# A change to a kernel

A Trainium2 kernel in raw Bass for eight cores. Each change is traced through the code before it is run; then its result is given, and at the end why.

## The inputs

From the reference program:

~~~python
D_MODEL = 1024
BATCH = 4
SEQ = 4096
DEPTH = 1
DEC_BATCH = 128
DEC_SEQ = 4
PAST_LEN = 16384
D_MIX = D_MODEL
D_ATTN = D_MIX // 2
D_GMLP = D_MIX - D_ATTN
HEAD_DIM = 64
N_HEADS = D_ATTN // HEAD_DIM
N_KV = 2
GQA = N_HEADS // N_KV
WINDOW = 128
ROPE_THETA = 10000.0
CHUNK = 128
G_DIM = 64
G_HEADS = D_GMLP // G_DIM
D_FF = 2816
EPS = 1e-6
Q_W = N_HEADS * HEAD_DIM
KV_W = N_KV * HEAD_DIM
D_IN = Q_W + 2 * KV_W + 2 * D_GMLP
def setup_inputs(seed: int = 0) -> dict:
    key = jax.random.key(seed)
    ks = jax.random.split(key, 24)
    f32 = jnp.float32
    w_buf = min(WINDOW, PAST_LEN)
    def nrm(k, shape, scale):
        return jax.random.normal(k, shape, f32) * scale
    def gain(k, shape):
        return 1.0 + 0.02 * jax.random.normal(k, shape, f32)
    return {
        "x_prompt": nrm(ks[0], (BATCH, SEQ, D_MODEL), 1.0),
        "x_sample": nrm(ks[1], (DEC_BATCH, DEC_SEQ, D_MODEL), 1.0),
        "cache_k_win": nrm(ks[2], (DEPTH, DEC_BATCH, w_buf, N_KV, HEAD_DIM), 1.0),
        "cache_v_win": nrm(ks[3], (DEPTH, DEC_BATCH, w_buf, N_KV, HEAD_DIM), 1.0),
        "norm_ffn1": gain(ks[4], (DEPTH, D_MODEL)),
        "ffn1_gate": nrm(ks[5], (DEPTH, D_MODEL, D_FF), D_MODEL ** -0.5),
        "ffn1_up": nrm(ks[6], (DEPTH, D_MODEL, D_FF), D_MODEL ** -0.5),
        "ffn1_down": nrm(ks[7], (DEPTH, D_FF, D_MODEL), D_FF ** -0.5),
        "norm_mix": gain(ks[8], (DEPTH, D_MODEL)),
        "w_in": nrm(ks[9], (DEPTH, D_MODEL, D_IN), D_MODEL ** -0.5),
        "attn_sinks": nrm(ks[10], (DEPTH, N_HEADS), 0.5),
        "gmlp_v_norm": gain(ks[11], (DEPTH, D_GMLP)),
        "gmlp_w_s": nrm(ks[12], (DEPTH, G_HEADS, CHUNK, CHUNK), CHUNK ** -0.5),
        "gmlp_b_s": gain(ks[13], (DEPTH, G_HEADS, CHUNK)),
        "norm_attn_out": gain(ks[14], (DEPTH, D_ATTN)),
        "norm_gmlp_out": gain(ks[15], (DEPTH, D_GMLP)),
        "w_out": nrm(ks[16], (DEPTH, D_MIX, D_MODEL), D_MIX ** -0.5),
        "norm_ffn2": gain(ks[17], (DEPTH, D_MODEL)),
        "ffn2_gate": nrm(ks[18], (DEPTH, D_MODEL, D_FF), D_MODEL ** -0.5),
        "ffn2_up": nrm(ks[19], (DEPTH, D_MODEL, D_FF), D_MODEL ** -0.5),
        "ffn2_down": nrm(ks[20], (DEPTH, D_FF, D_MODEL), D_FF ** -0.5),
        "norm_final": gain(ks[21], (D_MODEL,)),
    }
~~~

## The kernel

This version passes the check below. Parts that the changes do not touch are left out, as marked.

~~~python
# ... lines 1 to 4 stand in the diff
import concourse.mybir as mybir
from concourse.bass_utils import run_bass_kernel_spmd
F32 = mybir.dt.float32
BF16 = mybir.dt.bfloat16
AF = mybir.ActivationFunctionType
ALU = mybir.AluOpType
P = 128
NTILES = 18
LAST = NTILES - 1
GT = 6
TOK = GT * P
NX = 12
TS = 384
DM = 1024
# ... lines 19 to 24 left out
EPS = 1e-6
GELU_C0 = 0.7978845608028654
GELU_SQ = 0.044715 ** 0.5
Z_OFF = {"q": 0, "kv": 512, "u": 768, "gv": 1280}
# ... lines 29 to 38 left out
def slot_tiles(s):
    if s == 0:
        return list(range(2 * GT))
    return list(range(1, GT)) if SLOTS[s] == (1, 0) else list(range(GT))
# ... lines 43 to 49 left out
def tile_no(s, j):
    return GT * SLOTS[s][1] + j
def row_no(s, j):
    return GT + j if s == STAGED else tile_no(s, j) % NX
# ... lines 54 to 80 left out
def base(gt):
    return FIRST[MIX_SLOT[gt // GT]] + MIX_DELAY[gt // GT] + MIX_STEP * (gt % GT)
def stages(u):
    return [(gt, u - base(gt)) for gt in range(NTILES) if -2 <= u - base(gt) <= 20]
def make_preps():
    at, no = {}, {}
    for s in range(len(SLOTS)):
        tiles = slot_tiles(s)
        for i, j in enumerate(tiles):
            no[s, j] = len(no)
            if s == 0 and j >= GT:
# ... lines 92 to 100 left out
    return at, no
PREP_AT, PREP_NO = make_preps()
# ... lines 103 to 105 left out
FIN_AT = {}
for _u, _x in enumerate(UNITS):
    if _x[0] == "dn" and SLOTS[_x[1]][0] == 1 and _x[2] == 1 and _x[4] == 1:
        FIN_AT[_u] = (_x[1], _x[3])
FIN_NO = {k: i for i, k in enumerate(FIN_AT.values())}
# ... lines 111 to 121 left out
def preps(u):
    return PREPS_BY_UNIT.get(u, [])
def late(gt):
    return 3 if gt == LAST else 0
def make_ring():
    number, free = {}, []
    def take(kind, key, sem, count):
        number[kind, key] = len(free)
        free.append((sem, count))
    def take_prep(s, j):
        take("t", (s, j), "v_hT", PREP_NO[s, j] + 1)
    for j in range(3):
        take_prep(0, j)
    for u in range(NU):
        x = UNITS[u]
        if u == 1:
# ... lines 138 to 143 stand in the diff
            take("g", n, "v_gs", n + 1)
            take("u", n, "v_hid", n + 1)
        else:
            d = DN_NO[x[1:]]
            take("d", d, "v_dres", d + 1)
        for s, j in preps(u):
            take_prep(s, j)
    return number, free
RING_NO, RING_FREE = make_ring()
def make_squares():
    no = {}
    for j in range(GT):
        no["prep", 0, j] = len(no)
    for u in range(-1, NU + TAIL):
# ... lines 158 to 164 stand in the diff
            if st == 8 and gt > 0:
                no["gv", gt] = len(no)
            if st == 13 and gt > 0:
                no["yg", gt] = len(no)
            if st == 14 + late(gt) and gt > 0:
                no["ya", gt] = len(no)
    return no
SQ_NO = make_squares()
# ... lines 173 to 183 stand in the diff
    nc = bass.Bass("TRN2", target_bir_lowering=False)
    es = contextlib.ExitStack()
    def din(name, shape, dt=F32):
        return nc.dram_tensor(name, list(shape), dt, kind="ExternalInput").ap()
    def dout(name, shape, dt=F32):
        return nc.dram_tensor(name, list(shape), dt, kind="ExternalOutput").ap()
    def sb(name, shape, dt):
        return es.enter_context(nc.sbuf_tensor(name, list(shape), dt))
    xin = din("xin", [NTILES, P, DM])
# ... lines 193 to 201 left out
    wout_d = din("wout", [KC, P, DM])
    gfin_d = din("gfin", [P, DM])
# ... lines 204 to 214 left out
    aside_d = nc.dram_tensor("aside", [2 * GT, P, DM], F32, kind="Internal").ap()
    scr_d = nc.dram_tensor("scr", [P, 6176], BF16, kind="Internal").ap()
    yout = dout("yout", [NTILES - 1, P, DM])
# ... lines 218 to 223 left out
    xres = sb("xres", [P, NX, DM], F32)
# ... lines 225 to 230 left out
    xsp = [sb(f"xsp{i}", [P, DM], BF16) for i in range(2)]
    xsm = sb("xsm", [P, DM], BF16)
    hTm = sb("hTm", [P, KC, 128], BF16)
    junk = sb("junk", [P, DM], BF16)
    mhalf = sb("mhalf", [P, 1], F32)
    stat = sb("stat", [P, 32], F32)
    gfin = sb("gfins", [P, DM], F32)
# ... lines 238 to 259 left out
    ya = sb("ya", [P, 512], F32)
# ... lines 261 to 263 left out
    yg = sb("yg", [P, 512], F32)
# ... lines 265 to 267 left out
    S = {n: es.enter_context(nc.semaphore(n)) for n in SEM_NAMES}
    d_x = [es.enter_context(nc.semaphore(f"d_x{i}")) for i in range(NX)]
# ... lines 270 to 292 left out
    def w_out(kc, a, b):
        return wreg[:, 14336 + kc * DM + a: 14336 + kc * DM + b]
# ... lines 295 to 309 left out
    def pe_program(e):
        def ring_bank(kind, key):
            a = RING_NO[kind, key]
            if a >= 3:
                sem, count = RING_FREE[a - 3]
                e.wait_ge(S[sem], count)
            return a % 3
        def norm_transpose(s, j):
            n = PREP_NO[s, j]
            b = ring_bank("t", (s, j))
            e.wait_ge(S["v_xsp"], n + 1)
            for kc in range(KC):
                i = e.transpose(bank_bf(b)[:, kc * 128:(kc + 1) * 128], xsp[n % 2][:, kc * 128:(kc + 1) * 128], identb)
            i.then_inc(S["pe_nt"], 1)
        def gate_up(s, c, si):
# ... lines 325 to 328 left out
            if c == 0:
                e.wait_ge(S["v_hT"], PREP_NO[s, (st + w - 1) // P] + 1)
# ... lines 331 to 353 left out
        def mix_transpose(gt):
            e.wait_ge(S["a_xsm"], gt + 1)
            if gt == 0:
                e.wait_ge(S["a_ktc"], CACHE_PARTS)
            if gt >= 1:
                e.wait_ge(S["a_kT"], gt)
            if gt >= 2:
                e.wait_ge(S["a_qT"], gt - 1)
                if gt % GT == 0:
# ... lines 363 to 367 left out
            i.then_inc(S["pe_ntm"], 1)
# ... lines 369 to 373 left out
        def q_proj(gt):
            e.wait_ge(S["v_hTm"], gt + 1)
            e.wait_ge(S["d_win"], 128)
            if gt >= 2:
                e.wait_ge(S["v_u"], gt - 1)
            project(4, "q", 512, "pe_q")
        def kv_proj(gt):
            e.wait_ge(S["v_hTm"], gt + 1)
# ... lines 382 to 384 left out
            if gt == 1:
                e.wait_ge(S["v_ropeR"], 1)
            if gt >= 2:
                e.wait_ge(S["v_gv"], gt - 1)
            project(5, "kv", 256, "pe_kv")
        def u_proj(gt):
            e.wait_ge(S["v_ropeR"], gt + 1)
            project(4, "u", 512, "pe_uz")
        def gv_proj(gt):
            e.wait_ge(S["v_ropeR"], gt + 1)
            e.wait_ge(S["a_vaug"], gt + 1)
            project(5, "gv", 512, "pe_gv")
        def qk_transpose(gt):
            e.wait_ge(S["v_kdup"], gt + 1)
            e.wait_ge(S["v_hTm"], gt + 1)
            if gt >= 1:
                e.wait_ge(S["v_qkr"], gt)
            if gt >= 2:
                e.wait_ge(S["v_yg1"], gt - 1)
            for j in (range(4, 6) if gt == 0 else range(6)):
                i = e.transpose(bank_bf(3)[:, j * 128:(j + 1) * 128], qkr[:, j * 128:(j + 1) * 128], identb)
            i.then_inc(S["pe_qkT"], 1)
        def scores(gt, blk):
            ks = kT[(gt - 1 + blk) % 2]
            e.wait_ge(S["a_kT"], gt + 1)
            e.wait_ge(S["a_qT"], gt)
            for par in range(2):
                if blk == 0 and gt >= 2:
                    e.wait_ge(S["v_x2"], gt - 1)
                if blk == 1:
                    e.wait_ge(S["a_exp"], 4 * (gt - 1) + par + 1)
# ... lines 416 to 420 left out
                i.then_inc(S["pe_sc"], 1)
        def attend(gt):
            e.wait_ge(S["p_mask"], 4 * gt)
            e.wait_ge(S["a_vaug"], gt + 1)
            for g in range(2):
# ... lines 426 to 432 left out
                i.then_inc(S["pe_pv"], 1)
        def sample_scores(gt, part):
            if part == 0:
                e.wait_ge(S["a_kT"], gt + 1)
                e.wait_ge(S["a_qT"], gt)
# ... lines 438 to 452 left out
        def sample_attend(gt, part):
            if part == 0:
                e.wait_ge(S["v_smask"], 4)
                e.wait_ge(S["d_ldv"], 16)
                e.wait_ge(S["a_vaug"], gt + 1)
                e.wait_ge(S["v_u"], gt)
# ... lines 459 to 469 left out
        def sample_transpose(gt):
            e.wait_ge(S["a_soT"], 1)
            e.wait_ge(S["a_sexp"], 4)
            for g in range(2):
                for hh in range(4):
                    i = e.transpose(ps[0:64, 6 + g, hh * 65:(hh + 1) * 65],
                                    ya[0:65, (4 * g + hh) * 64:(4 * g + hh + 1) * 64], identf[0:65, 0:65])
                i.then_inc(S["pe_pv"], 1)
        def gmlp(gt):
            e.wait_ge(S["v_gvn"], gt)
            if gt % GT < GT - 1:
                e.wait_ge(S["v_hTm"], gt + 2)
# ... lines 482 to 491 left out
            i.then_inc(S["pe_gm"], 1)
        def c_transpose(gt):
            e.wait_ge(S["v_yan"], gt)
            e.wait_ge(S["a_ygn"], gt)
            if gt % GT < GT - 1:
                e.wait_ge(S["a_kT"], gt + 2)
                e.wait_ge(S["a_qT"], gt + 1)
# ... lines 499 to 502 left out
        def out_proj(gt):
            e.wait_ge(S["v_cT"], gt)
            e.wait_ge(S["d_wout"], 128)
            e.wait_ge(S["v_ya"], 2 * gt)
# ... lines 507 to 511 left out
        def keep_busy(n):
            for _ in range(n):
                e.matmul(bank(7), lhsT=identb, rhs=masks[:, 1:5, :], start=True, stop=True)
        def mix_step(gt, st):
# ... lines 516 to 529 left out
            elif st == 15 + late(gt):
                c_transpose(gt)
            elif st == 16 + late(gt):
# ... lines 533 to 552 left out
                i.then_inc(S["pe_bs"], 1)
            if u == SETUP_C + 3:
                e.wait_ge(S["a_bsamp"], 1)
                e.matmul(ps[0:64, 5, :], lhsT=rep[:, :], rhs=bsamp, start=True, stop=True).then_inc(S["pe_ws"], 1)
        def cache_transpose(k):
            e.wait_ge(S["v_ckb"], k + 1)
            if k >= 1:
                e.wait_ge(S["a_ktc"], k)
            for i in range(8):
# ... lines 562 to 576 stand in the diff
            else:
                down(*UNITS[u][1:])
            for gt, st in stages(u):
                mix_step(gt, st)
            for s, j in preps(u):
                norm_transpose(s, j)
            if u < FIRST[1]:
                setup(u)
            if u - 5 in CACHE_AT:
                cache_transpose(CACHE_AT.index(u - 5))
    def act_program(e):
        def square_sum(key, src, width, col):
# ... lines 589 to 595 stand in the diff
            f, g = SLOTS[s]
            if s == STAGED:
                e.wait_ge(S[f"d_st{j % 3}"], 16 * (j // 3 + 1))
            elif f == 0:
                e.wait_ge(d_x[tile_no(s, j) % NX], 16)
            else:
                e.wait_ge(S["v_x2"], tile_no(s, j))
            if n >= 8:
                e.wait_ge(S["v_xsp"], n - 7)
            square_sum(("prep", s, j), x_row(s, j), DM, 16 + n % 8)
        def prep_scale(s, j):
# ... lines 607 to 612 stand in the diff
            n = FIN_NO[s, j]
            e.wait_ge(S["v_dres"], DN_NO[s, 1, j, 1] + 1)
            if n >= 4:
                e.wait_ge(S["v_fin"], n - 3)
            square_sum(("fin", (s, j)), xres[:, row_no(s, j), :], DM, 24 + n % 4)
        def gate_tanh(s, c, si):
            w = slot_segs(s)[si][1]
            n = gu_no(s, c, si)
            e.wait_ge(S["pe_g"], n + 1)
            if n >= 2:
                e.wait_ge(S["v_hid"], n - 1)
            e.activation(out=th[n % 2][:, 0:w], in_=ps[:, RING_NO["g", n] % 3, 0:w], func=AF.Tanh,
                         scale=0.5).then_inc(S["a_th"], 1)
        def mix_sum(gt):
            if gt < GT:
                e.wait_ge(S["v_dres"], DN_NO[0, 1, gt, 1] + 1)
            else:
                e.wait_ge(d_x[gt % NX], 48 if gt < NX else 32)
            if gt >= 2:
                e.wait_ge(S["a_xsm"], gt - 1)
            square_sum(("mix", gt), xres[:, gt % NX, :], DM, gt % 2)
        def mix_scale(gt):
            e.wait_ge(S["p_rx"], gt + 1)
            if gt >= 1:
                e.wait_ge(S["pe_ntm"], gt)
            e.activation(out=xsm[:, :], in_=xres[:, gt % NX, :], func=AF.Identity,
                         scale=stat[:, gt % 2:gt % 2 + 1]).then_inc(S["a_xsm"], 1)
        def yg_scale(gt):
            if gt >= 2:
                e.wait_ge(S["pe_cT"], gt - 1)
            e.wait_ge(S["p_ryg"], gt)
            e.activation(out=ygn[:, :], in_=yg[:, :], func=AF.Identity, scale=stat[:, 4:5]).then_inc(S["a_ygn"], 1)
        def v_evac(gt):
            e.wait_ge(S["pe_kv"], gt + 1)
            if gt >= 3:
                e.wait_ge(S["pe_pv"], 2 * (gt - 2))
            if gt >= 16:
                if gt == LAST:
                    e.wait_ge(S["d_okv"], 32)
                e.activation(out=vro[:, :], in_=ps[:, 5, 128:256], func=AF.Copy).then_inc(S["a_vro"], 1)
            e.activation(out=vaug[gt % 3][:, :, 0:64], in_=ps[:, 5, 128:256].rearrange("p (g d) -> p g d", g=2),
                         func=AF.Copy).then_inc(S["a_vaug"], 1)
        def kq_evac(gt):
            e.wait_ge(S["pe_qkT"], gt + 1)
            if gt >= 2:
                e.wait_ge(S["pe_sc"], 4 * (gt - 1))
            e.activation(out=kT[gt % 2][:, :, :], in_=bank_bf(3)[:, 512:768].rearrange("p (g s) -> p g s", g=2),
                         func=AF.Copy).then_inc(S["a_kT"], 1)
            if gt > 0:
                e.activation(out=qT[:, :, :], in_=bank_bf(3)[:, 0:512].rearrange("p (j q) -> p j q", j=4),
                             func=AF.Copy).then_inc(S["a_qT"], 1)
        def u_square(gt):
            e.wait_ge(S["pe_uz"], gt)
            e.wait_ge(S["v_qkr"], gt)
            e.wait_ge(S["v_kdup"], gt + 1)
            if gt >= 16:
                e.wait_ge(S["v_kro"], gt - 15)
            e.activation(out=gl_u, in_=bank(4), func=AF.Square, scale=GELU_SQ).then_inc(S["a_squ"], 1)
        def gv_square(gt):
            e.wait_ge(S["pe_gv"], gt)
            e.activation(out=gl_gv, in_=bank(5), func=AF.Square, scale=GELU_SQ).then_inc(S["a_sqgv"], 1)
        def u_tanh(gt):
            e.wait_ge(S["v_inu"], gt)
            e.activation(out=gl_u, in_=gl_u, func=AF.Tanh, scale=GELU_C0).then_inc(S["a_thu"], 1)
        def gv_tanh(gt):
            e.wait_ge(S["v_ingv"], gt)
            e.activation(out=gl_gv, in_=gl_gv, func=AF.Tanh, scale=GELU_C0).then_inc(S["a_thgv"], 1)
        def gv_sum(gt):
            e.wait_ge(S["v_gv"], gt)
            if gt >= 2:
                e.wait_ge(S["v_gvn"], gt - 1)
            if gt == LAST:
                e.wait_ge(S["v_gvo"], 1)
            square_sum(("gv", gt), gv_s, 512, 2)
        def ya_sum(gt):
            e.wait_ge(S["v_ya"], 2 * gt)
            if gt >= 2:
                e.wait_ge(S["v_yan"], gt - 1)
            square_sum(("ya", gt), ya[:, :], 512, 3)
        def yg_sum(gt):
            e.wait_ge(S["v_yg2"], gt)
            if gt >= 2:
                e.wait_ge(S["a_ygn"], gt - 1)
            square_sum(("yg", gt), yg[:, :], 512, 4)
        def exps(gt, blk):
            if gt == 1:
                e.wait_ge(S["d_scr"], 32 * CACHE_PARTS)
            for par in range(2):
                pi = 2 * blk + par
                e.wait_ge(S["pe_sc"], 4 * (gt - 1) + pi + 1)
                if gt >= 2:
                    e.wait_ge(S["pe_pv"], 2 * (gt - 1))
                e.activation(out=PT[:, pi, :], in_=bank(6 + par), func=AF.Exp, scale=0.125).then_inc(S["a_exp"], 1)
        def sample_exps(gt):
            e.wait_ge(S["pe_pv"], 2 * (gt - 1))
            e.wait_ge(S["pe_ssc"], 1)
            for par in range(2):
                e.activation(out=PT[:, par, 0:256], in_=ps[:, 6 + par, 0:256], func=AF.Exp,
                             scale=0.125).then_inc(S["a_sexp"], 1)
                e.activation(out=PT[0:64, 2 + par, 0:256], in_=ps[0:64, 6 + par, 256:512], func=AF.Exp,
                             scale=0.125).then_inc(S["a_sexp"], 1)
        def sample_evac(gt):
            e.wait_ge(S["pe_spv"], 1)
            e.wait_ge(S["v_yan"], gt - 1)
            e.activation(out=ya[0:65, :], in_=ps[0:65, 4, :], func=AF.Copy).then_inc(S["a_soT"], 1)
        def mix_early(gt, st):
            if st == 13 and gt > 0:
                yg_sum(gt)
            if st == -2:
                if gt >= 2:
                    e.wait_ge(S["v_ropeR"], gt - 1)
# ... lines 724 to 735 left out
            elif st == 14 + late(gt):
# ... lines 737 to 769 left out
            e.activation(out=vaugc_s.rearrange("p (b g d) -> p b g d", b=4, g=2)[:, :, :, 0:64],
                         in_=cvst.rearrange("p (b g d) -> p b g d", b=4, g=2), func=AF.Copy).then_inc(S["a_vaugc"], 1)
        def cache_keys(k):
            e.wait_ge(S["pe_ktc"], k + 1)
            if k >= 1:
                e.wait_ge(S["d_scr"], 32 * k)
            e.activation(out=kTc_s, in_=bank_bf(3), func=AF.Copy).then_inc(S["a_ktc"], 1)
        e.dma_start(out=masks[:, :, :], in_=masks_d.rearrange("p (m q) -> p m q", m=5)).then_inc(S["d_c0"], 16)
# ... lines 778 to 797 stand in the diff
                mix_after(gt, st)
            if u < FIRST[1]:
                setup(u)
            if u - 4 in CACHE_AT:
                cache_values(CACHE_AT.index(u - 4))
# ... lines 803 to 820 stand in the diff
            n = PREP_NO[s, j]
            e.wait_ge(S["pe_nt"], n + 1)
            if s > 0 and j == slot_tiles(s)[0]:
                e.wait_ge(S["pe_u"], UNIT_GU[FIRST[s]])
            e.tensor_tensor(out=hT_cols(j * P, (j + 1) * P),
# ... lines 826 to 834 stand in the diff
            if n == 0:
                e.wait_ge(S["d_gfin"], 16)
            e.wait_ge(S["p_rf"], n + 1)
            e.scalar_tensor_tensor(out=row, in0=row, scalar=stat[:, 24 + n % 4:25 + n % 4], in1=gfin[:, :],
                                   op0=ALU.mult, op1=ALU.mult).then_inc(S["v_fin"], 1)
        def gate_prod(s, c, si):
            st, w = slot_segs(s)[si]
            n = gu_no(s, c, si)
            t = th[n % 2][:, 0:w]
            e.wait_ge(S["a_th"], n + 1)
            e.scalar_tensor_tensor(out=t, in0=t, scalar=1.0, in1=ps[:, RING_NO["g", n] % 3, 0:w], op0=ALU.add,
                                   op1=ALU.mult).then_inc(S["v_gs"], 1)
        def up_prod(s, c, si):
# ... lines 848 to 852 left out
            e.tensor_tensor(out=hid_cols(c % HC, st, st + w), in0=ps[:, RING_NO["u", n] % 3, 0:w], in1=t,
                            op=ALU.mult).then_inc(S["v_hid"], 1)
        def residual(s, h, j, m):
            d, gt = DN_NO[s, h, j, m], tile_no(s, j)
            rows = 64 if gt == LAST else P
            xr = xres[0:rows, row_no(s, j), m * 512:(m + 1) * 512]
            if h == 1:
                e.wait_ge(S["v_dres"], DN_NO[s, 0, j, m] + 1)
            elif SLOTS[s][0] == 0:
                e.wait_ge(d_x[row_no(s, j)], 32 if s == STAGED else 16)
            else:
                e.wait_ge(S["v_x2"], gt)
# ... lines 865 to 873 stand in the diff
                e.wait_ge(S["pe_kv"], gt)
            if gt >= 2:
                e.wait_ge(S["pe_gv"], gt - 1)
            e.tensor_tensor(out=hTm[:, :, :], in0=bank_bf(3).rearrange("p (k q) -> p k q", k=KC),
                            in1=gfm[:, 1, :].unsqueeze(2).broadcast_to([P, KC, 128]), op=ALU.mult).then_inc(S["v_hTm"], 1)
        def rotary(gt):
            h0 = 8 if gt == 0 else 0
            tab = ropet[gt % 2]
# ... lines 882 to 885 left out
            if gt > 0:
                e.wait_ge(S["pe_q"], gt)
            if gt == 0:
                e.wait_ge(S["a_vaugc"], CACHE_PARTS)
            e.wait_ge(S["pe_kv"], gt + 1)
            e.wait_ge(S["a_vaug"], gt + 1)
            e.wait_ge(S[f"d_rope{gt % 2}"], 16 * (gt // 2 + 1))
            e.tensor_tensor(out=ropeA[:, 64 * h0:640].rearrange("p (h d) -> p h d", d=64),
                            in0=z.rearrange("p (h d) -> p h d", d=64),
                            in1=tab[:, 0:64].unsqueeze(1).broadcast_to([P, nh, 64]),
                            op=ALU.mult).then_inc(S["v_ropeA"], 1)
            e.tensor_tensor(out=r4[:, :, 0, :], in0=z4[:, :, 1, :],
                            in1=tab[:, 64:96].unsqueeze(1).broadcast_to([P, nh, 32]), op=ALU.mult)
            e.tensor_tensor(out=r4[:, :, 1, :], in0=z4[:, :, 0, :],
                            in1=tab[:, 96:128].unsqueeze(1).broadcast_to([P, nh, 32]),
                            op=ALU.mult).then_inc(S["v_ropeR"], 1)
            e.wait_ge(S["v_ropeA"], gt + 1)
            e.wait_ge(S["v_ropeR"], gt + 1)
            if gt >= 1:
                e.wait_ge(S["pe_qkT"], gt)
            e.tensor_tensor(out=qkr[:, 512:768].rearrange("p (g u d) -> p g u d", g=2, u=2),
                            in0=ropeA[:, 512:640].rearrange("p (g d) -> p g d", g=2).unsqueeze(2).broadcast_to([P, 2, 2, 64]),
                            in1=ropeR[:, 512:640].rearrange("p (g d) -> p g d", g=2).unsqueeze(2).broadcast_to([P, 2, 2, 64]),
                            op=ALU.add).then_inc(S["v_kdup"], 1)
            if gt >= 16:
                if gt == LAST:
                    e.wait_ge(S["d_okv"], 32)
                e.tensor_tensor(out=kro[:, :], in0=ropeA[:, 512:640], in1=ropeR[:, 512:640],
                                op=ALU.add).then_inc(S["v_kro"], 1)
            if gt > 0:
                e.tensor_tensor(out=qkr[:, 0:512], in0=ropeA[:, 0:512], in1=ropeR[:, 0:512],
                                op=ALU.add).then_inc(S["v_qkr"], 1)
        def u_inner(gt):
            e.wait_ge(S["a_squ"], gt)
            e.scalar_tensor_tensor(out=gl_u, in0=gl_u, scalar=1.0, in1=bank(4), op0=ALU.add,
                                   op1=ALU.mult).then_inc(S["v_inu"], 1)
        def u_out(gt):
            e.wait_ge(S["a_thu"], gt)
            if gt == 1:
                e.wait_ge(S["d_scr"], 32 * CACHE_PARTS)
            e.scalar_tensor_tensor(out=u_s, in0=gl_u, scalar=1.0, in1=bank(4), op0=ALU.add,
                                   op1=ALU.mult).then_inc(S["v_u"], 1)
        def gv_inner(gt):
            e.wait_ge(S["a_sqgv"], gt)
            e.scalar_tensor_tensor(out=gl_gv, in0=gl_gv, scalar=1.0, in1=bank(5), op0=ALU.add,
                                   op1=ALU.mult).then_inc(S["v_ingv"], 1)
        def gv_out(gt):
            e.wait_ge(S["a_thgv"], gt)
            if gt == LAST:
# ... lines 935 to 943 stand in the diff
                e.wait_ge(S["pe_gm"], gt - 1)
            e.scalar_tensor_tensor(out=gvnb[:, :], in0=gv_s, scalar=stat[:, 2:3], in1=gvg[:, :],
                                   op0=ALU.mult, op1=ALU.mult).then_inc(S["v_gvn"], 1)
            if gt >= 16:
                e.scalar_tensor_tensor(out=gv_s, in0=gv_s, scalar=stat[:, 2:3], in1=gvg[:, :],
                                       op0=ALU.mult, op1=ALU.mult).then_inc(S["v_gvo"], 1)
        def attn_out(gt, g):
            if gt == 1 and g == 0:
# ... lines 952 to 954 left out
            den = stat[:, 8 + 4 * g:12 + 4 * g]
            e.wait_ge(S["pe_pv"], n)
            e.tensor_tensor(out=den.unsqueeze(2), in0=pv[:, :, 64:65], in1=esink[:, 4 * g:4 * g + 4].unsqueeze(2),
                            op=ALU.add).then_inc(S["v_den"], 1)
            e.wait_ge(S["v_den"], n)
            e.reciprocal(out=den, in_=den).then_inc(S["v_rec"], 1)
            e.wait_ge(S["v_rec"], n)
            if gt == LAST:
                e.wait_ge(S["pe_pv"], n - g + 1)
            e.tensor_tensor(out=ya[:, g * 256:(g + 1) * 256].rearrange("p (h d) -> p h d", d=64), in0=pv[:, :, 0:64],
                            in1=den.unsqueeze(2).broadcast_to([P, 4, 64]), op=ALU.mult).then_inc(S["v_ya"], 1)
        def sample_masks(gt):
            for par in range(2):
                for part in range(2):
# ... lines 969 to 971 left out
                    e.tensor_tensor(out=prob, in0=prob,
                                    in1=masks[0:rows, 3, mcol:mcol + 64].unsqueeze(1).broadcast_to([rows, 4, 64]),
                                    op=ALU.mult).then_inc(S["v_smask"], 1)
        def yg_make(gt):
            bcol = 8 if gt == LAST else 0
            e.wait_ge(S["pe_gm"], gt)
            e.tensor_tensor(out=yg[:, :].rearrange("p (h d) -> p h d", d=64),
                            in0=bank(3).rearrange("p (h d) -> p h d", d=64),
                            in1=bsT[:, bcol:bcol + 8].unsqueeze(2).broadcast_to([P, 8, 64]),
                            op=ALU.add).then_inc(S["v_yg1"], 1)
# ... lines 982 to 999 stand in the diff
                e.wait_ge(S["pe_op"], gt - 1)
            e.tensor_tensor(out=cT[:, :, :], in0=bank_bf(3).rearrange("p (k q) -> p k q", k=KC),
                            in1=gfm[:, 3, :].unsqueeze(2).broadcast_to([P, KC, 128]), op=ALU.mult).then_inc(S["v_cT"], 1)
        def mix_residual(gt):
            e.wait_ge(S["pe_op"], gt)
            for a in range(2):
                xr = xres[:, gt % NX, a * 512:(a + 1) * 512]
# ... lines 1007 to 1025 stand in the diff
                sample_masks(gt)
            elif st == 15 + late(gt):
                ya_scale(gt)
# ... lines 1029 to 1038 stand in the diff
            if st == 1:
                mix_gain(gt)
            elif st == 3:
                rotary(gt)
            elif gt == 0:
                return
            elif st == 12 + late(gt):
                attn_out(gt, 0)
            elif st == 15 + late(gt):
                c_gain(gt)
            elif st == 16 + late(gt):
                mix_residual(gt)
        def setup(u):
            if u == SETUP_C:
                e.wait_ge(S["d_c1"], 144)
                e.tensor_copy(out=identf[:, :], in_=identb)
                e.tensor_tensor(out=wsT[:, :, :], in0=wsraw.rearrange("p (h t) -> p h t", h=8),
                                in1=trilT.unsqueeze(1).broadcast_to([P, 8, 128]), op=ALU.mult)
                e.tensor_tensor(out=ws4b[:, :, :], in0=ws4r[:, :].rearrange("p (h s) -> p h s", h=8),
                                in1=tril4[:, :].rearrange("p (h s) -> p h s", h=8), op=ALU.mult)
# ... lines 1059 to 1061 left out
            if u == SETUP_C + 4:
                e.wait_ge(S["pe_ws"], 1)
                e.tensor_tensor(out=wsamp[:, :, :], in0=ps[0:64, 5, :].rearrange("p (h t) -> p h t", h=8),
                                in1=dmask[:, :].unsqueeze(1).broadcast_to([64, 8, 64]), op=ALU.mult).then_inc(S["v_wsamp"], 1)
        def cache_copy(k):
            if k == 0:
                e.memset(vaugc_s.rearrange("p (b g d) -> p b g d", b=4, g=2)[:, :, :, 64:65], 1.0).then_inc(S["v_ones"], 1)
            else:
                e.wait_ge(S["pe_ktc"], k)
            e.wait_ge(S["d_ck"], 16 * (k + 1))
            e.tensor_copy(out=ckb.rearrange("p (bg u d) -> p bg u d", u=2, d=64),
# ... lines 1073 to 1102 stand in the diff
                mix_early(gt, st)
            if u < NU and UNITS[u][0] == "gu":
                gate_prod(*UNITS[u][1:])
            for gt, st in stages(u):
                mix_middle(gt, st)
            if u < NU:
                if UNITS[u][0] == "gu":
                    up_prod(*UNITS[u][1:])
                else:
# ... lines 1112 to 1114 left out
            for s, j in preps(u):
# ... lines 1116 to 1120 left out
    def pool_program(e):
# ... lines 1122 to 1130 left out
            if s > KEEP_FROM[k] and c in KEPT[k]:
                qk = (NFC * KEEP_FROM[k] + c) % 3
                e.wait_ge(S[f"d_keep{qk}"], 16 * kept_count(KEEP_FROM[k], c))
                e.dma_start(out=gus[q % 3][:, :], in_=keep_d[k, c, :, :]).then_inc(S[f"d_gu{q % 3}"], 16)
            else:
                e.dma_start(out=gus[q % 3][:, :], in_=wgu_d[SLOTS[s][0]][c, :, :]).then_inc(S[f"d_gu{q % 3}"], 16)
        def load_wd(s, h, m, part):
            a, b = WD_PART[part]
            if part == 0 and (s, h) != (0, 0):
# ... lines 1140 to 1154 stand in the diff
            for par in range(2):
                pi = 2 * blk + par
                prob = PT[:, pi, :].rearrange("p (h q) -> p h q", h=4)
                e.wait_ge(S["a_exp"], 4 * (gt - 1) + pi + 1)
                e.tensor_tensor(out=prob, in0=prob, in1=masks[:, mi, :].unsqueeze(1).broadcast_to([P, 4, 128]),
# ... lines 1160 to 1177 stand in the diff
                e.wait_ge(S["pe_u"], UNIT_GU[FIRST[1]])
                e.wait_ge(S["v_setup"], 1)
            if k == KC - 1:
                e.wait_ge(S["pe_dn"], DN_NO[0, 1, 2 * GT - 1, 1] + 1)
# ... lines 1182 to 1187 stand in the diff
        prep_rsqrt(0, 1)
        prep_rsqrt(0, 2)
        load_gu(2)
        prep_rsqrt(0, 3)
        prep_rsqrt(0, 4)
        prep_rsqrt(0, 5)
        for u in range(NU + TAIL):
            if u - 2 in FIN_AT:
                fin_rsqrt(*FIN_AT[u - 2])
            for s, j in preps(u + 2):
# ... lines 1198 to 1215 left out
    def sp_program(e):
        def load_x(gt):
            i = GT + gt - NX if gt >= NX else gt
            if gt >= NX:
                e.wait_ge(S[f"d_aside{i - GT}"], 16)
            e.dma_start(out=xres[:, i, :], in_=xin[gt, :, :]).then_inc(d_x[i], 16)
        def put_aside(s, j):
            gt, i = (j, j) if s == 0 else (tile_no(s, j), GT + j)
            e.wait_ge(S["v_dres"], DN_NO[s, 1, j, 1] + 1)
            e.dma_start(out=aside_d[gt - GT, :, :], in_=xres[:, i, :]).then_inc(S[f"d_aside{i - GT}"], 16)
        def take_back(gt):
            i = gt % NX
            if gt < NX:
                e.wait_ge(S[f"d_aside{gt - GT}"], 32)
            elif i > 0:
                e.wait_ge(d_y[i], 16)
            else:
                e.wait_ge(S["a_xsm"], 1)
            e.dma_start(out=xres[:, i, :], in_=aside_d[gt - GT, :, :]).then_inc(d_x[i], 16)
        def load_staged(j):
# ... lines 1236 to 1239 left out
            if j >= 3:
                e.wait_ge(S["v_xsp"], PREP_NO[STAGED, j - 3] + 1)
            else:
                e.wait_ge(S["pe_dn"], 2 * 2 * GT)
# ... lines 1244 to 1261 left out
        def store_y(s, j):
            gt = tile_no(s, j)
            e.wait_ge(S["v_fin"], FIN_NO[s, j] + 1)
            e.dma_start(out=yout[gt - 1, :, :], in_=xres[:, row_no(s, j), :]).then_inc(d_y[row_no(s, j)], 16)
        def mix_step(gt, st):
            if gt < 16:
                return
            if st == 4:
                e.wait_ge(S["v_kro"], gt - 15)
                e.wait_ge(S["a_vro"], gt - 15)
# ... lines 1272 to 1277 left out
                        e.dma_start(out=vws_o[:, 124 + t, :], in_=vro[t * 16:(t + 1) * 16, :]).then_inc(S["d_okv2"], 16)
            if st == 7 and gt == LAST:
                e.wait_ge(S["pe_gv"], LAST)
                e.wait_ge(S["d_scr"], 32 * CACHE_PARTS)
                e.dma_start(out=wreg[:, 0:4096], in_=scr_d[:, 0:4096]).then_inc(S["d_ldk"], 16)
                e.dma_start(out=wreg[:, 4096:6176], in_=scr_d[:, 4096:6176]).then_inc(S["d_ldv"], 16)
            if st == 11:
                e.wait_ge(S["v_gvo"], gt - 15)
                if gt < LAST:
# ... lines 1287 to 1293 stand in the diff
                         (rep[:, :], rep_d[:, :]), (dmask[:, :], dmask_d[:, :])):
            e.dma_start(out=dst, in_=src).then_inc(S["d_c1"], 16)
        for u in range(NU + TAIL):
            if u < NU and UNITS[u][0] == "gu" and UNITS[u][1] in KEEP_FROM and UNITS[u][2] in KEPT[KEEP_FROM.index(UNITS[u][1])] and UNITS[u][3] == 0:
                keep_gu(UNITS[u][1], UNITS[u][2])
            if u - 1 in CACHE_AT:
                load_cache(CACHE_AT.index(u - 1))
            if u - 8 in CACHE_AT:
# ... lines 1302 to 1304 left out
            for j in range(GT):
                if u == PREP_AT[STAGED, j] - 5:
                    load_staged(j)
            if u - 3 in FIN_AT and FIN_AT[u - 3][0] != 3:
                store_y(*FIN_AT[u - 3])
# ... lines 1310 to 1312 left out
            if u < NU and UNITS[u][0] == "dn" and UNITS[u][1] in (0, 1) and UNITS[u][2] == 1 and UNITS[u][4] == 1:
                if UNITS[u][1] == 1 or UNITS[u][3] >= GT:
                    put_aside(UNITS[u][1], UNITS[u][3])
                if UNITS[u][1] == 1 and UNITS[u][3] == 1:
                    take_back(GT)
            if u == FIRST[2]:
                take_back(GT + 1)
            if u in (FIRST[2] + 5, FIRST[2] + 10, FIRST[2] + 15, FIRST[2] + 20):
                e.wait_ge(S["pe_u"], UNIT_GU[u])
                take_back(GT + 1 + (u - FIRST[2]) // 5)
            if FIRST[1] + 4 <= u < FIRST[1] + 22 and (u - FIRST[1] - 4) % 3 == 0:
                e.wait_ge(S["pe_u"], UNIT_GU[u])
                load_x(NX + (u - FIRST[1] - 4) // 3)
# ... lines 1326 to 1341 left out
        for i in range(NX):
            e.wait_ge(d_y[i], 32 if 1 <= i < GT else 16)
# ... lines 1344 to 1476 left out
~~~

## The check

Each version is built for the chip and then run in the instruction-level simulator with its race detector on. The run must end, and the outputs must be finite and agree with the reference within bounds. A version can fail by a data race, a semaphore race, a deadlock, NaN or inf, wrong values, a read of memory that it has not written, or a refusal by the build. The simulator fills memory that was never written with NaN and refuses most reads of bytes that still belong to an earlier tile.

## Change 1, to the kernel above

~~~diff
--- before.py
+++ after.py
@@ -1,4 +1,5 @@
 import contextlib
+import itertools
 import numpy as np
 import ml_dtypes
 import concourse.bass as bass
@@ -138,6 +139,7 @@
             take_prep(0, 3)
         if u == 2:
             take_prep(0, 4)
+        if u == 3:
             take_prep(0, 5)
         if x[0] == "gu":
             n = gu_no(*x[1:])
@@ -158,7 +160,11 @@
         if u - 1 in FIN_AT:
             no["fin", FIN_AT[u - 1]] = len(no)
         for s, j in preps(u + 3):
-            no["prep", s, j] = len(no)
+            if s > 0:
+                no["prep", s, j] = len(no)
+        for s, j in preps(u + 2):
+            if s == 0:
+                no["prep", s, j] = len(no)
         for gt, st in stages(u):
             if st == -2:
                 no["mix", gt] = len(no)
@@ -173,11 +179,11 @@
 SEM_NAMES = (
     "d_c0 d_c1 d_gfin d_ck d_cv d_scr d_ldk d_ldv d_gu0 d_gu1 d_gu2 d_wd0 d_wd1 d_win d_wout d_aside0 d_aside1 d_aside2 d_aside3 d_aside4 d_aside5 d_rope0 d_rope1 d_st0 d_st1 d_st2 "
     "d_keep0 d_keep1 d_keep2 d_okv d_okv2 d_og d_oc v_half v_setup a_esink pe_bs a_bsamp pe_ws v_wsamp v_ones v_ckb a_vaugc pe_ktc a_ktc "
-    "a_sq v_msp p_rp v_xsp pe_nt v_hT v_msf p_rf v_fin "
+    "a_sq p_eps p_rp v_xsp pe_nt v_hT p_rf v_fin "
     "pe_g pe_u a_th v_gs v_hid pe_dn v_dres "
-    "v_msx p_rx a_xsm pe_ntm v_hTm pe_q pe_kv pe_uz pe_gv a_vaug a_vro v_ropeA v_ropeR v_qkr v_kdup v_kro "
-    "pe_qkT a_kT a_qT a_squ v_inu a_thu v_u a_sqgv v_ingv a_thgv v_gv v_msgv p_rgv v_gvn v_gvo "
-    "pe_sc a_exp p_mask pe_pv v_den v_rec v_ya pe_gm v_yg1 v_yg2 v_msya p_rya v_msyg p_ryg v_yan a_ygn "
+    "p_rx a_xsm pe_ntm v_hTm pe_q pe_kv pe_uz pe_gv a_vaug a_vro v_ropeA v_ropeR v_qkr v_kdup v_kro "
+    "pe_qkT a_kT a_qT a_squ v_inu a_thu v_u a_sqgv v_ingv a_thgv v_gv p_rgv v_gvn v_gvo "
+    "pe_sc a_exp p_mask pe_pv v_den v_rec v_ya pe_gm v_yg1 v_yg2 p_rya p_ryg v_yan a_ygn "
     "pe_cT v_cT pe_op v_x2 pe_ssc a_sexp v_smask pe_spv a_soT"
 ).split()
 def build_program():
@@ -562,15 +568,16 @@
                 t = e.transpose(bank_bf(3)[:, i * 128:(i + 1) * 128], ckb[:, i * 128:(i + 1) * 128], identb)
             t.then_inc(S["pe_ktc"], 1)
         e.wait_ge(S["d_c0"], 32)
-        keep_busy(20)
+        keep_busy(12)
         for j in range(3):
             norm_transpose(0, j)
-            keep_busy((18, 3, 6)[j])
+            keep_busy((8, 8, 6)[j])
         for u in range(NU):
             if u == 1:
                 norm_transpose(0, 3)
             if u == 2:
                 norm_transpose(0, 4)
+            if u == 3:
                 norm_transpose(0, 5)
             if UNITS[u][0] == "gu":
                 gate_up(*UNITS[u][1:])
@@ -589,7 +596,7 @@
             n = SQ_NO[key]
             if n >= 1:
                 e.wait_ge(S["a_sq"], n)
-            e.activation(out=junk[:, 0:width], in_=src, func=AF.Square,
+            e.activation(out=junk[:, 0:width], in_=src, func=AF.Square, scale=width ** -0.5,
                          accum_out=stat[:, col:col + 1]).then_inc(S["a_sq"], 1)
         def prep_sum(s, j):
             n = PREP_NO[s, j]
@@ -607,6 +614,7 @@
             n = PREP_NO[s, j]
             e.wait_ge(S["p_rp"], n + 1)
             e.wait_ge(S["pe_nt"], n - 1)
+            e.wait_ge(S["v_xsp"], n)
             e.activation(out=xsp[n % 2][:, :], in_=x_row(s, j), func=AF.Identity,
                          scale=stat[:, 16 + n % 8:17 + n % 8]).then_inc(S["v_xsp"], 1)
         def fin_sum(s, j):
@@ -778,20 +786,23 @@
         e.dma_start(out=gfm[:, :, :], in_=gfm_d.rearrange("p (g k) -> p g k", g=4)).then_inc(S["d_c0"], 16)
         e.wait_ge(S["v_half"], 1)
         e.activation(out=stat[:, 31:32], in_=mhalf[:, :], func=AF.Square)
-        for j in range(GT):
+        for j in range(4):
             prep_sum(0, j)
-            if j == 4:
-                prep_scale(0, 3)
-        prep_scale(0, 4)
+        prep_scale(0, 3)
         for u in range(NU + TAIL):
-            if u == 1:
-                prep_scale(0, 5)
             if u < NU and UNITS[u][0] == "gu":
                 gate_tanh(*UNITS[u][1:])
             if u - 1 in FIN_AT:
                 fin_sum(*FIN_AT[u - 1])
+            if u in (0, 1):
+                prep_sum(0, 4 + u)
+                prep_scale(0, 4 + u)
             for s, j in preps(u + 3):
-                prep_sum(s, j)
+                if s > 0:
+                    prep_sum(s, j)
+            for s, j in preps(u + 2):
+                if s == 0:
+                    prep_sum(s, j)
             for gt, st in stages(u):
                 mix_early(gt, st)
             for gt, st in stages(u):
@@ -803,18 +814,13 @@
             if u - 6 in CACHE_AT:
                 cache_keys(CACHE_AT.index(u - 6))
     def dve_program(e):
-        def mean_of(col, width, eps):
-            return e.tensor_scalar(out=stat[:, col:col + 1], in0=stat[:, col:col + 1], scalar1=1.0 / width,
-                                   scalar2=eps, op0=ALU.mult, op1=ALU.add)
-        def prep_mean(s, j):
-            n = PREP_NO[s, j]
-            e.wait_ge(S["a_sq"], SQ_NO["prep", s, j] + 1)
-            mean_of(16 + n % 8, DM, EPS).then_inc(S["v_msp"], 1)
         def prep_scale(s, j):
             n = PREP_NO[s, j]
             e.wait_ge(S["p_rp"], n + 1)
             if n >= 2:
                 e.wait_ge(S["pe_nt"], n - 1)
+            if n == GT:
+                e.wait_ge(S["v_xsp"], n)
             e.tensor_scalar(out=xsp[n % 2][:, :], in0=x_row(s, j), scalar1=stat[:, 16 + n % 8:17 + n % 8], scalar2=None,
                             op0=ALU.mult).then_inc(S["v_xsp"], 1)
         def prep_gain(s, j):
@@ -826,9 +832,6 @@
                             in0=bank_bf(RING_NO["t", (s, j)] % 3).rearrange("p (k q) -> p k q", k=KC),
                             in1=gfm[:, 2 * SLOTS[s][0], :].unsqueeze(2).broadcast_to([P, KC, 128]),
                             op=ALU.mult).then_inc(S["v_hT"], 1)
-        def fin_mean(s, j):
-            e.wait_ge(S["a_sq"], SQ_NO["fin", (s, j)] + 1)
-            mean_of(24 + FIN_NO[s, j] % 4, DM, EPS).then_inc(S["v_msf"], 1)
         def fin_scale(s, j):
             n = FIN_NO[s, j]
             row = xres[:, row_no(s, j), :]
@@ -865,9 +868,6 @@
             e.wait_ge(S["pe_dn"], d + 1)
             e.scalar_tensor_tensor(out=xr, in0=ps[0:rows, RING_NO["d", d] % 3, :], scalar=0.25, in1=xr, op0=ALU.mult,
                                    op1=ALU.add).then_inc(S["v_dres"], 1)
-        def mix_mean(gt):
-            e.wait_ge(S["a_sq"], SQ_NO["mix", gt] + 1)
-            mean_of(gt % 2, DM, EPS).then_inc(S["v_msx"], 1)
         def mix_gain(gt):
             e.wait_ge(S["pe_ntm"], gt + 1)
             if gt >= 1:
@@ -935,9 +935,6 @@
                 e.wait_ge(S["d_og"], 16)
             e.scalar_tensor_tensor(out=gv_s, in0=gl_gv, scalar=1.0, in1=bank(5), op0=ALU.add,
                                    op1=ALU.mult).then_inc(S["v_gv"], 1)
-        def gv_mean(gt):
-            e.wait_ge(S["a_sq"], SQ_NO["gv", gt] + 1)
-            mean_of(2, 512, 4 * EPS).then_inc(S["v_msgv"], 1)
         def gv_norm(gt):
             e.wait_ge(S["p_rgv"], gt)
             if gt >= 2:
@@ -982,18 +979,12 @@
             e.wait_ge(S["v_yg1"], gt)
             e.scalar_tensor_tensor(out=yg[:, :], in0=yg[:, :], scalar=0.5, in1=u_s, op0=ALU.mult,
                                    op1=ALU.mult).then_inc(S["v_yg2"], 1)
-        def ya_mean(gt):
-            e.wait_ge(S["a_sq"], SQ_NO["ya", gt] + 1)
-            mean_of(3, 512, EPS).then_inc(S["v_msya"], 1)
         def ya_scale(gt):
             if gt >= 2:
                 e.wait_ge(S["pe_cT"], gt - 1)
             e.wait_ge(S["p_rya"], gt)
             e.tensor_scalar(out=yan[:, :], in0=ya[:, :], scalar1=stat[:, 3:4], scalar2=None,
                             op0=ALU.mult).then_inc(S["v_yan"], 1)
-        def yg_mean(gt):
-            e.wait_ge(S["a_sq"], SQ_NO["yg", gt] + 1)
-            mean_of(4, 512, EPS).then_inc(S["v_msyg"], 1)
         def c_gain(gt):
             e.wait_ge(S["pe_cT"], gt)
             if gt >= 2:
@@ -1007,19 +998,15 @@
                 i = e.tensor_tensor(out=xr, in0=bank(6 + a), in1=xr, op=ALU.add)
             i.then_inc(S["v_x2"], 1)
         def mix_early(gt, st):
-            if st == -1:
-                mix_mean(gt)
-            elif gt == 0:
+            if gt == 0:
                 return
-            elif st == 6:
+            if st == 6:
                 u_inner(gt)
             elif st == 7:
                 gv_inner(gt)
                 u_out(gt)
             elif st == 8:
                 gv_out(gt)
-            elif st == 9:
-                gv_mean(gt)
             elif st == 10:
                 gv_norm(gt)
             elif st == 12 and gt == LAST:
@@ -1029,10 +1016,6 @@
         def mix_middle(gt, st):
             if st == 13 + late(gt) and gt > 0:
                 attn_out(gt, 1)
-            if st == 13 and gt > 0:
-                yg_mean(gt)
-            if st == 14 + late(gt) and gt > 0:
-                ya_mean(gt)
         def mix_after(gt, st):
             if st == 12 and gt > 0:
                 yg_make(gt)
@@ -1073,30 +1056,22 @@
                           in_=ckst.rearrange("p (bg d) -> p bg d", d=64).unsqueeze(2).broadcast_to([P, 8, 2, 64])
                           ).then_inc(S["v_ckb"], 1)
         e.memset(mhalf[:, :], -0.5).then_inc(S["v_half"], 1)
-        prep_mean(0, 0)
         prep_scale(0, 0)
         e.wait_ge(S["d_c0"], 32)
         prep_gain(0, 0)
-        prep_mean(0, 1)
         prep_scale(0, 1)
         prep_gain(0, 1)
-        prep_mean(0, 2)
         prep_scale(0, 2)
         prep_gain(0, 2)
-        for j in range(3, GT):
-            prep_mean(0, j)
         for u in range(NU + TAIL):
             if u == 1:
                 prep_gain(0, 3)
             if u == 2:
                 prep_gain(0, 4)
+            if u == 3:
                 prep_gain(0, 5)
-            if u - 2 in FIN_AT:
-                fin_mean(*FIN_AT[u - 2])
             if u - 3 in FIN_AT:
                 fin_scale(*FIN_AT[u - 3])
-            for s, j in preps(u + 2):
-                prep_mean(s, j)
             for s, j in preps(u + 1):
                 prep_scale(s, j)
             for gt, st in stages(u):
@@ -1140,15 +1115,19 @@
                 e.wait_ge(S["pe_dn"], DN_NO[(s, 0, slot_tiles(s)[-1], m) if h == 1 else (s - 1, 1, slot_tiles(s - 1)[-1], m)] + 1)
             e.dma_start(out=wds[m][:, a:b, :].rearrange("p c d -> p (c d)"),
                         in_=wd_d[SLOTS[s][0]][2 * h + m, :, a * 512:b * 512]).then_inc(S[f"d_wd{m}"], 16)
-        def power(col):
+        powers = itertools.count(1)
+        def power(col, eps=EPS):
+            e.tensor_scalar(out=stat[:, col:col + 1], in0=stat[:, col:col + 1], scalar1=eps, scalar2=None,
+                            op0=ALU.add).then_inc(S["p_eps"], 1)
+            e.wait_ge(S["p_eps"], next(powers))
             return e.tensor_tensor(out=stat[:, col:col + 1], in0=stat[:, col:col + 1], in1=mhalf[:, 0:1], op=ALU.pow)
         def prep_rsqrt(s, j):
             n = PREP_NO[s, j]
-            e.wait_ge(S["v_msp"], n + 1)
+            e.wait_ge(S["a_sq"], SQ_NO["prep", s, j] + 1)
             power(16 + n % 8).then_inc(S["p_rp"], 1)
         def fin_rsqrt(s, j):
             n = FIN_NO[s, j]
-            e.wait_ge(S["v_msf"], n + 1)
+            e.wait_ge(S["a_sq"], SQ_NO["fin", (s, j)] + 1)
             power(24 + n % 4).then_inc(S["p_rf"], 1)
         def mask(gt, blk):
             mi = 1 if blk else (2 if gt == 1 else 0)
@@ -1160,18 +1139,18 @@
                                 op=ALU.mult).then_inc(S["p_mask"], 1)
         def mix_step(gt, st):
             if st == -1:
-                e.wait_ge(S["v_msx"], gt + 1)
+                e.wait_ge(S["a_sq"], SQ_NO["mix", gt] + 1)
                 power(gt % 2).then_inc(S["p_rx"], 1)
             elif gt == 0:
                 return
             elif st == 9:
-                e.wait_ge(S["v_msgv"], gt)
-                power(2).then_inc(S["p_rgv"], 1)
+                e.wait_ge(S["a_sq"], SQ_NO["gv", gt] + 1)
+                power(2, 4 * EPS).then_inc(S["p_rgv"], 1)
             elif st == 14 + late(gt):
-                e.wait_ge(S["v_msya"], gt)
+                e.wait_ge(S["a_sq"], SQ_NO["ya", gt] + 1)
                 power(3).then_inc(S["p_rya"], 1)
             if st == 13:
-                e.wait_ge(S["v_msyg"], gt)
+                e.wait_ge(S["a_sq"], SQ_NO["yg", gt] + 1)
                 power(4).then_inc(S["p_ryg"], 1)
         def load_w_in(k):
             if k == 0:
@@ -1182,6 +1161,7 @@
             e.dma_start(out=w_in(k, 0, DIN), in_=win_d[k, :, :]).then_inc(S["d_win"], 16)
         def load_w_out(k):
             e.dma_start(out=w_out(k, 0, DM), in_=wout_d[k, :, :]).then_inc(S["d_wout"], 16)
+        e.wait_ge(d_x[0], 16)
         load_gu(0)
         prep_rsqrt(0, 0)
         load_gu(1)
@@ -1287,7 +1267,10 @@
                     e.dma_start(out=gvp_o[:, :], in_=gv_s).then_inc(S["d_og"], 16)
                 else:
                     e.dma_start(out=gvs_o[:, :], in_=gv_s[0:64, :]).then_inc(S["d_og"], 16)
-        for gt in range(2 * GT):
+        for gt in range(3):
+            load_x(gt)
+        e.wait_ge(d_x[1], 16)
+        for gt in range(3, 2 * GT):
             load_x(gt)
         for dst, src in ((gvg[:, :], gvg_d[:, :]), (esink[:, :], sinks_d[:, :]), (wsraw, wsT_d[:, :]), (trilT, trilT_d[:, :]),
                          (bsT[:, :], bsT_d[:, :]), (ws4r[:, :], ws4_d[:, :]), (tril4[:, :], tril4_d[:, :]),
~~~

### Trace

1. Hunks in order.
- `itertools` import.
- `make_ring`: `take_prep(0, 5)` moves from u=2 to u=3.
- `make_squares`: preps of s>0 are numbered at u+3, those of s==0 at u+2.
- Semaphores: `v_msp v_msf v_msx v_msgv v_msya v_msyg` go, `p_eps` comes.
- PE: fewer `keep_busy` matmuls on bank 7; `norm_transpose(0, 5)` moves to u=3.
- ACT: Square gets `scale=width ** -0.5`; `prep_scale` waits `v_xsp`; sums of tiles 4 and 5 move into the loop.
- DVE: every mean is removed; `prep_scale` waits `v_xsp` at n==6; `prep_gain(0, 5)` moves to u=3.
- Pool: `power` adds eps, then applies pow, and waits on `a_sq`; a `d_x[0]` wait precedes the loads.
- SP: a wait on `d_x[1]` after three loads.

2. Arithmetic. Square now gives the sum of x²/width, since scale applies before the function: for 1024 the factor is 1/32, for 512 it is 512 to the power -0.5. The old mean was sum/width + eps, with 4*EPS for column 2. Pool adds `eps`, and `power(2, 4 * EPS)` keeps the factor of four. `scale` is an immediate, and `tensor_scalar` with one op on a [P,1] fp32 SBUF column touches no PSUM. Same value up to rounding.

3. Inside `power`, does the pow read the added value? The add writes `stat[:, col]` and increments `p_eps`; `e.wait_ge(S["p_eps"], next(powers))` follows. Values are 1, 2, 3 in emission order, and only Pool increments. The Trainium skill's GPSIMD page says program order does not join the Q7 cores and asks for a wait on the producer's semaphore where a Pool instruction reads partitions that a different core wrote; here each core reads what it wrote itself, and the wait is present anyway.

4. `mhalf` is written by DVE (`e.memset(mhalf...)` with `v_half`). Pool used to be ordered behind it through `v_msp`, incremented on DVE after the memset. Who orders it now? ACT runs `e.wait_ge(S["v_half"], 1)` before any `prep_sum`, and Pool waits on `a_sq` from those sums. memset → `v_half` → ACT → `a_sq` → Pool: the chain stands.

5. Order of squares against `SQ_NO`. Numbers 0 to 5 belong to slot 0 tiles 0..5. ACT issues 0..3 before the loop, 4 at u=0, 5 at u=1. Each square waits `a_sq` >= its own number, so any other square issued at u=0 would need 6 and block tile 5 for ever. Candidates at u=0: `preps(3)` with s>0, `preps(2)` with s==0, a mix sum at st -2. Slot 1 preps and mix work lie far later. For `preps(2)`: `PREP_AT` of tiles j>=6 is set in omitted lines, so the number of (0,6) is not visible. At (0,6) in `preps(3)` it is summed at u=1, after tile 5, number 6. From there both sides read fin, preps(u+3) with s>0, preps(u+2) with s==0, then the stages. They agree.

6. The first trips with values. DVE tiles 0,1,2 give `v_xsp`=3. ACT `prep_scale(0, 3)` waits `p_rp`>=4, `pe_nt`>=2, `v_xsp`>=3. Pool issues `prep_rsqrt(0, 3)` after `a_sq`>=4, which the four sums give. Then Pool stands at `a_sq`>=5.
- u=0: ACT `gate_tanh` needs `pe_g`>=1, and PE unit 0 follows three transposes. Then sum 4, `a_sq`=5, Pool gives `p_rp`=5, and `prep_scale(0, 4)` waits `pe_nt`>=3 and `v_xsp`>=4.
- u=1: PE `norm_transpose(0, 3)` needs `v_xsp`>=4, satisfied; its ring index is 5 and waits index 2, `v_hT`>=3. `gate_tanh` of u=1 follows; then sum 5, `p_rp`=6, and scale 5 waits `pe_nt`>=4, which PE gave at the start of u=1.
- u=2: transpose 4 has index 8, waiting index 5, `v_hT`>=4 from `prep_gain(0, 3)` at DVE u=1.
- u=3: transpose 5 has index 11 and waits index 8, `v_hT`>=5 from DVE u=2.
No cycle appears in these.

7. Does a unit before u=3 need tile 5? `gate_up` for c==0 waits `v_hT` >= `PREP_NO[s, (st + w - 1) // P] + 1`. Segments of 384 tokens put segment 1 on tiles 3..5, thus `v_hT`>=6. If unit 2 were c==0, segment 1, PE would wait for a gain whose transpose lies behind it in the PE queue: deadlock. `UNITS` is built in omitted lines. The three `load_gu` calls before the loop fit units 0, 1, 2 being three chunks of segment 0, but do not prove it. Left open as a risk, not a finding.

8. `v_xsp` has two incrementers. DVE to ACT: ACT n=3 waits 3. ACT n=4, 5 wait 4 and 5. ACT to DVE: n=6 waits 6. Each increment is ordered behind the previous, so counts name one source. `xsp` slots: n=4 overwrites n=2 after `pe_nt`>=3, n=5 overwrites n=3 after `pe_nt`>=4, n=6 waits `pe_nt`>=5. Closed.

9. The removed DVE means took `a_sq` waits with them. Does a DVE write now run over a row that ACT still squares? `fin_scale` waits `p_rf`, given by Pool after `a_sq`. `gv_norm` waits `p_rgv` and precedes the next `gv_out`. `ya_scale` waits `p_rya` and precedes the next `attn_out`. For `yg`, `a_ygn` follows `p_ryg`, which follows the sum. For mix, `a_xsm` follows `p_rx`. Every consumer remains behind its sum.

10. Stat columns, reuse. Mix columns 0 and 1: `mix_sum` waits `a_xsm`>=gt-1, after the scale that read the column. Column 2: `v_gvn`>=gt-1, and for LAST also `v_gvo`>=1, covering the second reader. Columns 3 and 4: `v_yan` and `a_ygn`. Columns 16+n%8: `v_xsp`>=n-7. Columns 24+n%4: `v_fin`>=n-3. Pool's two in-place writes lie between `a_sq` and `p_r*`, inside each window.

11. Pool waits only on `a_sq`, monotone and incremented by ACT alone. Could Pool now meet a number that depends on its own later item? Previously it waited on the DVE mean of the same square, which waited on the same `a_sq` number. The dependence is a shorter form of the old one. For s==0 preps, sum (u+2), rsqrt (u+2) and DVE scale (u+1) still follow in that order.

12. New DMA waits. Pool's `e.wait_ge(d_x[0], 16)`: SP issues `load_x(0)` first and the full 16 means landed. The next increment of `d_x[0]` is `take_back(12)`, behind `a_xsm`>=1, which needs Pool's `p_rx`; no other increment can meet this wait. SP's `d_x[1]` wait follows its own load 1, and a later increment of that semaphore is issued by SP after it. No race.

13. Stage branches: `mix_early` on DVE returns for gt==0 and then starts at st 6; none of the remaining stages is dropped. `keep_busy` counts only shorten scratch writes to bank 7, which carry no semaphore.

14. Weighing. No printed line yields a certain fault. The riskiest new access is Pool's pow reading `mhalf` and the freshly added column; ACT's `v_half` wait and the `p_eps` wait close it. What remains is the unseen unit and prep order of steps 5 and 7, which would show as a deadlock. The forecast is a pass.

Verdict before the run: it passes the check (chance of passing: 80 in 100).

### Result

The version passed the check.

## Why change 1 passed

A near version failed with a semaphore race:

~~~text
SemaphoreRace: PE (I-93) waits for semaphore $148 v_xsp >= 3, which can be met by Activation (I-9857) (incremented it to 3) and also by DVE (I-11785) (incremented it to 4): on hardware the wait may pass after either.
~~~

From that version to this one:

~~~diff
--- before.py
+++ after.py
@@ -615,4 +615,5 @@
             e.wait_ge(S["p_rp"], n + 1)
             e.wait_ge(S["pe_nt"], n - 1)
+            e.wait_ge(S["v_xsp"], n)
             e.activation(out=xsp[n % 2][:, :], in_=x_row(s, j), func=AF.Identity,
                          scale=stat[:, 16 + n % 8:17 + n % 8]).then_inc(S["v_xsp"], 1)
@@ -819,4 +820,6 @@
             if n >= 2:
                 e.wait_ge(S["pe_nt"], n - 1)
+            if n == GT:
+                e.wait_ge(S["v_xsp"], n)
             e.tensor_scalar(out=xsp[n % 2][:, :], in0=x_row(s, j), scalar1=stat[:, 16 + n % 8:17 + n % 8], scalar2=None,
                             op0=ALU.mult).then_inc(S["v_xsp"], 1)
~~~

`v_xsp` has two incrementers: DVE scales tiles 0 to 2, ACT tiles 3 to 5, DVE from n=6 on. PE waits `e.wait_ge(S["v_xsp"], n + 1)`, so a count names a tile only if each increment it does not count is ordered after those it counts or after the wait.

In the passing kernel `p_rp`>=4 came through `v_msp`>=4. DVE issued `prep_mean(0, 3)` after `prep_scale(0, 2)`, and the skill calls its queue strict FIFO. The change removes the means: Pool now answers `a_sq` directly, so `p_rp`=4 no longer shows that DVE scaled tile 2. `pe_nt`>=2 shows only tiles 0 and 1 transposed.

The near version ran that way: PE's wait for 3 could be met by Activation (to 3) or DVE (to 4). These are ACT's tile 3 and DVE's tile 2: ACT's first scale waits `pe_nt`>=2, so tiles 0 and 1 had made the first two counts. PE could then transpose `xsp[0]` before tile 2 was in it; on a chip that would be stale data (not run).

ACT's `e.wait_ge(S["v_xsp"], n)`, with n=3, restores the order. The rule, that different increments must not meet one wait, comes from the message. The `n == GT` wait orders DVE's n=6 behind ACT's n=5; the message does not touch that hand-over.

The trace in hindsight. The forecast was right. Step 8 decided it: ACT n=3 waits 3, DVE n=6 waits 6, so each count names one source. It did not say what had ordered this before, the removed `prep_mean`; step 9 lists removed waits without it.

Two false steps. The first is step 11, "Pool waits only on `a_sq`". Pool also waits on `p_eps` in `power`, on `d_x[0]`, and on `a_exp` for the masks. Its conclusion on the square order still holds. The second is step 13, that the `keep_busy` counts "only shorten" the scratch writes: the count after tile 1 rises from 3 to 8, though the total falls from 47 to 34. Those matmuls still carry no semaphore, so nothing follows from it.

Steps 5 and 7 rested on left-out lines, the place of (0,6) and the order of `UNITS`. The pass shows no deadlock from either in that run.

To carry over. When a change removes instructions on one engine that fed another, check whether their queue position also ordered two engines' increments of a shared semaphore, here `v_xsp`, and whether a new wait or another chain replaces it, or the uncounted increment comes after the wait it could meet.
